# A change to a kernel

A Trainium2 kernel in raw Bass. Each change is traced through the code before it is run; then its result is given, and at the end why.

## The inputs

From the reference program:

~~~python
D_MODEL = 1024
BATCH = 1
SEQ = 1024
DEPTH = 1
DEC_BATCH = 8
DEC_SEQ = 16
PAST_LEN = 1024
CHUNK = 64
A_PAST_CHUNKS = 8
A_BAND = A_PAST_CHUNKS + 1
A_REACH = A_PAST_CHUNKS * CHUNK
N_HEADS_A = 8
HEAD_DIM_A = 64
WIDTH_A = N_HEADS_A * HEAD_DIM_A
REL_CLIP = 128
N_HEADS_B = 4
HEAD_DIM_B = 128
WIDTH_B = N_HEADS_B * HEAD_DIM_B
CONV_W = 4
B_CONV_DIM = 3 * WIDTH_B
N_HEADS_X = 4
HEAD_DIM_X = D_MODEL // N_HEADS_X
N_MEM = 256
D_FF = 2816
EPS = 1e-6
OFF_A = 0
OFF_B = OFF_A + 3 * WIDTH_A
OFF_Z = OFF_B + B_CONV_DIM
OFF_BETA = OFF_Z + WIDTH_B
OFF_DECAY = OFF_BETA + N_HEADS_B
OFF_GATE = OFF_DECAY + N_HEADS_B
N_IN = OFF_GATE + 2 * D_MODEL
kernel_name = 'hybrid_stream_band_attn_gated_delta_step'
~~~

The reference program's inputs, by name, type and shape:

~~~text
x_prompt: float32 [1, 1024, 1024]
x_sample: float32 [8, 16, 1024]
cache_a_k: float32 [1, 8, 512, 8, 64]
cache_a_v: float32 [1, 8, 512, 8, 64]
state_b_conv: float32 [1, 8, 3, 1536]
state_b_s: float32 [1, 8, 4, 128, 128]
cache_mem_k: float32 [1, 8, 256, 4, 256]
cache_mem_v: float32 [1, 8, 256, 4, 256]
mem_prompt: float32 [1, 256, 1024]
ffn1_norm: float32 [1, 1024]
ffn1_w_gate: float32 [1, 1024, 2816]
ffn1_w_up: float32 [1, 1024, 2816]
ffn1_w_down: float32 [1, 2816, 1024]
mix_norm: float32 [1, 1024]
w_in: float32 [1, 1024, 5640]
a_rel_bias: float32 [1, 8, 257]
b_conv_w: float32 [1, 4, 1536]
b_a_log: float32 [1, 4]
b_dt_bias: float32 [1, 4]
b_out_norm: float32 [1, 128]
w_branch_a: float32 [1, 512, 1024]
w_branch_b: float32 [1, 512, 1024]
w_mix_out: float32 [1, 1024, 1024]
xattn_norm: float32 [1, 1024]
mem_norm: float32 [1, 1024]
xattn_wq: float32 [1, 1024, 1024]
xattn_wk: float32 [1, 1024, 1024]
xattn_wv: float32 [1, 1024, 1024]
xattn_wo: float32 [1, 1024, 1024]
ffn2_norm: float32 [1, 1024]
ffn2_w_gate: float32 [1, 1024, 2816]
ffn2_w_up: float32 [1, 1024, 2816]
ffn2_w_down: float32 [1, 2816, 1024]
final_norm: float32 [1024]
~~~

## The kernel

This version passes the check below. Parts that the changes do not touch are left out, as marked.

~~~python
from contextlib import ExitStack
import numpy as np
import concourse.bass as bass
from concourse import mybir
F32 = mybir.dt.float32
F32R = mybir.dt.float32r
ALU = mybir.AluOpType
ACT = mybir.ActivationFunctionType
AX_X = mybir.AxisListType.X
P = 128
D = 1024
KD = D // P
SEQ = 1024
DB, DS = 8, 16
T = SEQ + DB * DS
NT_TILES = T // P
THIRD = T // 3
FF = 2816
NFF = FF // P
# ... lines 20 to 30 left out
NPS = 4
class Counter:
    def __init__(self, nc, ctx, name):
        self.sem = ctx.enter_context(nc.semaphore(name))
        self.base = 0
        self.at_stage = []
    def at(self, k):
        return self.base + k
# ... lines 39 to 42 left out
def last_use(j, turn):
    same = sharing(j, turn)
    at = same.index(j)
    return (0, same[at - 1]) if at else (1, same[-1])
def load_units(sp, k, first, turns, turn, at_turn=None, then=None):
# ... lines 48 to 60 left out
    if turns > 1:
        with sp.Fori(1, turns) as i:
# ... lines 63 to 67 left out
    for j in range(k.ahead):
        users = sharing(j, turn) or [turn - 1]
        sp.wait_ge(k.unit_split.sem, k.unit_split.at(turn * (turns - 1) + users[-1] + 1))
        sp.dma_start(k.w_raw[j][:, :], k.units[first + turns * turn + j]).then_inc(k.raw_landed[j].sem, 16)
def units_ahead(k):
    return min(RING, k.turn_sizes[k.phase + 1]) if k.phase + 1 < len(k.turn_sizes) else 0
def split_units(pool, k, turns, jobs, first=None, left=None):
    turn = len(jobs)
    first = first or jobs
    def one(i, j):
        s, same = slot(j, turn), sharing(j, turn)
        back, last = last_use(j, turn)
        if not (isinstance(i, int) and i < back):
            used = first if isinstance(i, int) else jobs
            pool.wait_ge(k.dense_done.sem, k.dense_done.at(jobs[-1] * i + (used[last] - jobs[-1] * back)))
        elif left:
            pool.wait_ge(k.dense_done.sem, k.dense_done.at(left[s]))
        pool.wait_ge(k.raw_landed[s].sem, k.raw_landed[s].at(16 * len(same) * i + 16 * (same.index(j) + 1)))
        pool.tensor_tensor(k.w_hi[s][:, :], k.w_raw[s][:, :], k.zero[:, 0:1].to_broadcast([P, D]), ALU.add)\
            .then_inc(k.unit_hi.sem, 1)
        pool.wait_ge(k.unit_hi.sem, k.unit_hi.at(turn * i + (j + 1)))
        pool.tensor_tensor(k.w_lo[s][:, :], k.w_raw[s][:, :], k.w_hi[s][:, :].bitcast(F32),
                           ALU.subtract).then_inc(k.unit_split.sem, 1)
    for j in range(turn):
        if j or not k.split_ahead:
            one(0, j)
    if turns > 1:
        with pool.Fori(1, turns) as i:
            for j in range(turn):
                one(i, j)
    k.split_ahead = units_ahead(k) > 0
    if k.split_ahead:
        users = sharing(0, turn)
        pool.wait_ge(k.dense_done.sem, k.dense_done.at(jobs[-1] * (turns - 1) + jobs[users[-1]]))
        pool.wait_ge(k.raw_landed[0].sem, k.raw_landed[0].at(16 * len(users) * turns + 16))
        pool.tensor_tensor(k.w_hi[0][:, :], k.w_raw[0][:, :], k.zero[:, 0:1].to_broadcast([P, D]), ALU.add)\
            .then_inc(k.unit_hi.sem, 1)
        pool.wait_ge(k.unit_hi.sem, k.unit_hi.at(turns * turn + 1))
        pool.tensor_tensor(k.w_lo[0][:, :], k.w_raw[0][:, :], k.w_hi[0][:, :].bitcast(F32),
                           ALU.subtract).then_inc(k.unit_split.sem, 1)
def product(pe, out, tiles, n0, n1, between=None):
    last = len(tiles) - 1
    for part in range(3):
        if part == 1 and between:
            between()
        for i, (wh, wl, xh, xl) in enumerate(tiles):
            mm = pe.matmul(out, wl if part == 2 else wh, (xl if part == 1 else xh)[:, n0:n1],
                           start=(part == 0 and i == 0), stop=(part == 2 and i == last))
    return mm
def units_done(k, turns, turn):
    for u in range(turn):
        k.raw_landed[slot(u, turn)].base += 16 * turns
    for sig in (k.unit_hi, k.unit_split):
        sig.base += turns * turn
    k.next_unit += turns * turn
    k.phase += 1
class Stage:
    def __init__(self, k, sync, gpsimd, tensor, scalar, vector):
        self.k, self.number, self.phase, self.first_unit = k, len(k.stages), k.phase, k.next_unit
        self.sync, self.gpsimd, self.tensor, self.scalar, self.vector = sync, gpsimd, tensor, scalar, vector
        for c in k.counters:
            c.at_stage.append(c.base)
        k.stages.append(self)
    def enter(self):
        k = self.k
        for c in k.counters:
            c.base = c.at_stage[self.number]
        k.phase, k.next_unit = self.phase, self.first_unit
        k.ahead = min(RING, k.turn_sizes[self.phase]) if 0 < self.phase < len(k.turn_sizes) else 0
        k.split_ahead = self.phase > 1
        return self
def run_stages(nc, *stages):
    with nc.Block() as block:
        @block.sync
        def _(sp):
            for s in stages:
                s.enter().sync(sp)
        @block.gpsimd
        def _(pool):
            for s in stages:
                s.enter().gpsimd(pool)
        @block.tensor
        def _(pe):
            for s in stages:
                s.enter().tensor(pe)
        @block.scalar
        def _(act):
            for s in stages:
                s.enter().scalar(act)
        @block.vector
        def _(dve):
            for s in stages:
                s.enter().vector(dve)
class Filler:
    PIECES = 3 * KD
    def __init__(self, main, units, plan, ahead=0):
        self.main, self.units, self.plan, self.ahead = main, units, plan, ahead
        self.count = 3 * units
        assert sum(plan) == self.count * self.PIECES, sum(plan)
    def jobs(self):
        return tuple(3 * (u + 1) for u in range(self.main + self.units))
    def products(self, k, pe, i, place, xh, xl):
        turn, per_turn = self.main + self.units, 3 * (self.main + self.units)
        first = sum(self.plan[:place])
        for m in range(first, first + self.plan[place]):
            g, r = 3 * self.main + m // self.PIECES, m % self.PIECES
            u, n, part, c = g // 3, g % 3, r // KD, r % KD
            if r == 0:
                if n == 0:
                    pe.wait_ge(k.unit_split.sem, k.unit_split.at(turn * i + (turn * self.ahead + u + 1)))
                pe.wait_ge(k.evacuated.sem, k.evacuated.at(per_turn * i + (per_turn * self.ahead + g + 1)))
            w = (k.w_lo if part == 2 else k.w_hi)[slot(u, turn)]
            mm = pe.matmul(k.ps[g % 2][:, 0:THIRD], w[:, c * P:(c + 1) * P],
                           (xl if part == 1 else xh)[:, c, n * THIRD:(n + 1) * THIRD], start=(r == 0),
                           stop=(r == self.PIECES - 1))
            if r == self.PIECES - 1:
                mm.then_inc(k.dense_done.sem, 1)
    def finished(self, place, places=1):
        a = sum(self.plan[:place])
        b = sum(self.plan[:place + places])
        return [3 * self.main + g for g in range(self.count) if a < (g + 1) * self.PIECES <= b]
def ffn_phase(nc, k, name, norm, x, xh, xl, work, tail, bias_rows=None, memory=None):
    turns = NFF // 2
    h_hi = nc.alloc_sbuf_tensor_at(name + "_h_hi", [P, 2, T], F32R, offset=work)
    h_lo = nc.alloc_sbuf_tensor_at(name + "_h_lo", [P, 2, T], F32R, offset=work + 8 * T)
    gate = nc.alloc_sbuf_tensor_at(name + "_gate", [P, 3, THIRD], F32, offset=work + 16 * T)
# ... lines 194 to 200 stand in the diff
    def sync(sp):
# ... lines 202 to 208 stand in the diff
        def turn(i):
            order = order_of(i)
            for g, (u, n) in enumerate(order):
                if n == 0:
                    pe.wait_ge(k.unit_split.sem, k.unit_split.at(6 * i + (u + 1)))
                if order is by_third and u == 0:
                    norm.wait_split(pe, n)
                if memory and isinstance(i, int) and i == 0:
                    memory.bank_free(pe, g)
                if g < NPS:
                    pe.wait_ge(k.x_added.sem, k.x_added.at(24 * i + (g + 1)))
                else:
                    u0, n0 = order[g - NPS]
                    if u0 % 2 == 0:
                        pe.wait_ge(k.gate_ready.sem, k.gate_ready.at(6 * i + (u0 // 2 * 3 + n0 + 1)))
                    else:
                        pe.wait_ge(k.gate_used.sem, k.gate_used.at(6 * i + (u0 // 2 * 3 + n0 + 1 + 3)))
                tiles = [(k.w_hi[u % RING][:, c * P:(c + 1) * P], k.w_lo[u % RING][:, c * P:(c + 1) * P],
                          xh[:, c, :], xl[:, c, :]) for c in range(KD)]
                mm = product(pe, k.ps[g % NPS][:, 0:THIRD], tiles, n * THIRD, (n + 1) * THIRD,
                             (lambda: norm.total(pe, 2)) if order is by_third and g == 2 else None)
                mm.then_inc(k.dense_done.sem, 1)
                if order is by_third and g == 1:
                    norm.sums(pe, 2)
                if memory and isinstance(i, int) and i == 0 and g == 0:
                    memory.turn_last(pe)
            g = 12
            pe.wait_ge(k.unit_split.sem, k.unit_split.at(6 * i + 6))
            for n in range(3):
                pe.wait_ge(k.h_ready.sem, k.h_ready.at(6 * i + (3 + n + 1)))
                for d in range(KD):
                    if g >= 12 + NPS:
                        pe.wait_ge(k.x_added.sem, k.x_added.at(24 * i + (g - 12 + 1)))
                    elif g == 12:
                        pe.wait_ge(k.gate_ready.sem, k.gate_ready.at(6 * i + 6))
                    else:
                        pe.wait_ge(k.gate_used.sem, k.gate_used.at(6 * i + (g - 13 + 4 + 3)))
                    tiles = [(k.w_hi[1 + c][:, d * P:(d + 1) * P], k.w_lo[1 + c][:, d * P:(d + 1) * P],
                              h_hi[:, c, :], h_lo[:, c, :]) for c in range(2)]
                    mm = product(pe, k.ps[g % NPS][:, 0:THIRD], tiles, n * THIRD, (n + 1) * THIRD)
                    mm.then_inc(k.dense_done.sem, 1)
                    g += 1
                    if isinstance(i, int) and i == LAST and n >= 1 and d == 4:
                        tail.sums(pe, n - 1)
                    if isinstance(i, int) and i == LAST and n >= 1 and d == 5:
                        tail.total(pe, n - 1)
        if memory:
            memory.norm_split(pe)
        turn(0)
        with pe.Fori(1, LAST) as i:
            turn(i)
        turn(LAST)
    def scalar(act):
        def turn(i):
            at = {un: g for g, un in enumerate(order_of(i))}
            for c in range(2):
                for n in range(3):
                    g = at[2 * c, n]
                    act.wait_ge(k.dense_done.sem, k.dense_done.at(JOBS * i + (g + 1)))
                    act.wait_ge(k.gate_used.sem, k.gate_used.at(6 * i + (3 * c + n + 1)))
                    act.activation(gate[:, n, :], k.ps[g % NPS][:, 0:THIRD], ACT.Silu)\
                        .then_inc(k.gate_ready.sem, 1)
        def third_added(n):
            act.wait_ge(k.x_added.sem, k.x_added.at(24 * LAST + NPS + 8 * (n + 1)))
        if memory:
            memory.norm_split(act)
        if bias_rows:
            bias_rows.load(act)
        if norm:
            norm.square(act, 2)
            norm.gather(act, 2)
            norm.root(act, 2)
            norm.upper(act, 2)
        if bias_rows:
            act.wait_ge(k.unit_split.sem, k.unit_split.at(3))
            bias_rows.store(act)
        turn(0)
        with act.Fori(1, turns) as i:
            turn(i)
        if bias_rows:
            bias_rows.stored(act)
        if memory:
            memory.stored(act)
        act.preload_act_table_set("natural_log_exp_and_others")
        third_added(0)
        tail.square(act, 0)
        tail.gather(act, 0)
        tail.root(act, 0)
        third_added(1)
        tail.square(act, 1)
        if tail.out is None:
            tail.upper(act, 0)
        tail.gather(act, 1)
        tail.root(act, 1)
    def vector(dve):
        def turn(i):
            at = {un: g for g, un in enumerate(order_of(i))}
            for c in range(2):
                for n in range(3):
                    g = at[2 * c + 1, n]
                    j = 3 * c + n
                    cols = slice(n * THIRD, (n + 1) * THIRD)
                    dve.wait_ge(k.dense_done.sem, k.dense_done.at(JOBS * i + (g + 1)))
                    dve.wait_ge(k.gate_ready.sem, k.gate_ready.at(6 * i + (j + 1)))
                    up = k.ps[g % NPS][:, 0:THIRD]
                    dve.tensor_tensor(hid[:, j % 2, :], up, gate[:, n, :], ALU.mult).then_inc(k.hid_made.sem, 1)
                    dve.tensor_tensor(h_hi[:, c, cols], up, gate[:, n, :], ALU.mult)\
                        .then_inc(k.gate_used.sem, 1)
                    dve.wait_ge(k.hid_made.sem, k.hid_made.at(6 * i + (j + 1)))
                    dve.wait_ge(k.gate_used.sem, k.gate_used.at(6 * i + (j + 1 + 3)))
                    dve.tensor_tensor(h_lo[:, c, cols], hid[:, j % 2, :], h_hi[:, c, cols].bitcast(F32),
                                      ALU.subtract).then_inc(k.h_ready.sem, 1)
            g = 12
            for n in range(3):
                for d in range(KD):
                    dve.wait_ge(k.dense_done.sem, k.dense_done.at(JOBS * i + (g + 1)))
                    xs = x[:, d, n * THIRD:(n + 1) * THIRD]
                    dve.scalar_tensor_tensor(out=xs, in0=k.ps[g % NPS][:, 0:THIRD], scalar=0.5, in1=xs,
                                             op0=ALU.mult, op1=ALU.add).then_inc(k.x_added.sem, 1)
                    g += 1
                    if isinstance(i, int) and i == LAST and 12 + 13 < g <= 12 + 21:
                        tail.scale_chunk(dve, 0, g - 26)
                        if g == 33 and tail.out is None:
                            tail.lower_both(dve, 0)
        if norm:
            norm.scale(dve, 2)
            norm.lower_both(dve, 2)
        if bias_rows:
            bias_rows.spread(dve)
        turn(0)
        with dve.Fori(1, LAST) as i:
            turn(i)
        turn(LAST)
    stage = Stage(k, sync, gpsimd, tensor, scalar, vector)
    units_done(k, turns, 6)
    if norm:
        norm.done()
    k.dense_done.base += JOBS * turns
    k.x_added.base += 24 * turns
    for sig in (k.gate_used, k.gate_ready, k.hid_made, k.h_ready):
        sig.base += 6 * turns
    return stage
class NormSignals:
    def __init__(self, k, name):
        self.nsq, self.ntotal = k.counter(name + "_squared"), k.counter(name + "_total")
        self.nparts, self.ngathered = k.counter(name + "_parts"), k.counter(name + "_gathered")
        self.nln, self.nrinv = k.counter(name + "_ln"), k.counter(name + "_rinv")
        self.nscaled, self.nhi = k.counter(name + "_scaled"), k.counter(name + "_upper")
        self.nsplit = [k.counter(f"{name}_lower{h}") for h in range(2)]
        self.nout = [k.counter(f"{name}_stored{b}") for b in range(2)]
class Norm:
    def __init__(self, nc, k, signals, name, x, gains, hi, lo, work, width, cols, squares_at,
                 rinv_at=None, out=None):
        self.k, self.s, self.x, self.gains, self.hi, self.lo, self.out = k, signals, x, gains, hi, lo, out
        self.nb, self.width = width // cols, cols
        self.tmp = nc.alloc_sbuf_tensor_at(name + "_tmp", [P, 2, KD, cols], F32, offset=work)
        self.rinv = nc.alloc_sbuf_tensor_at(name + "_rinv", [P, 2, cols], F32,
                                            offset=work + 8 * KD * cols if rinv_at is None else rinv_at)
        self.squares = nc.alloc_sbuf_tensor_at(name + "_squares", [P, KD, width], F32, offset=squares_at)
    def cols(self, n):
        return slice(n * self.width, (n + 1) * self.width)
    def square(self, act, n):
        s = self.s
        for h in range(2):
            c = slice(4 * h, 4 * h + 4)
            act.activation(self.squares[:, c, self.cols(n)], self.x[:, c, self.cols(n)], ACT.Square)\
                .then_inc(s.nsq.sem, 1)
    def sums(self, pe, n):
        k, s = self.k, self.s
        for c in range(KD):
            if c % 4 == 0:
                pe.wait_ge(s.nsq.sem, s.nsq.at(2 * n + c // 4 + 1))
            r = 32 * (c % 4)
            mm = pe.matmul(k.ps[4 + n][r:r + 32, 0:self.width], k.ones[:, 0:32], self.squares[:, c, self.cols(n)],
                           start=(c < 4), stop=(c >= 4), tile_position=(0, r))
        mm.then_inc(s.nparts.sem, 1)
    def total(self, pe, n):
        k, s = self.k, self.s
        pe.wait_ge(s.ngathered.sem, s.ngathered.at(n + 1))
        pe.matmul(k.ps[4 + n][:, 0:self.width], k.ones[:, :], self.rinv[:, n % 2, :], start=True, stop=True)\
            .then_inc(s.ntotal.sem, 1)
    def gather(self, act, n):
        k, s = self.k, self.s
        act.wait_ge(s.nparts.sem, s.nparts.at(n + 1))
        if n >= 2:
            act.wait_ge(s.nscaled.sem, s.nscaled.at(2 * (n - 1)))
        act.activation(self.rinv[:, n % 2, :], k.ps[4 + n][:, 0:self.width], ACT.Copy).then_inc(s.ngathered.sem, 1)
# ... lines 396 to 472 left out
def last_norm_phase(nc, k, norm):
# ... lines 474 to 484 left out
    def scalar(act):
        act.wait_ge(k.x_added.sem, k.x_added.at(NPS))
# ... lines 487 to 495 left out
class Core:
    def __init__(self, nc, ctx):
# ... lines 498 to 500 left out
        at = (nc.sbuf_base + 63) // 64 * 64
# ... lines 502 to 514 left out
        self.ps = [self.psum[:, b, :] for b in range(8)]
        self.raw_landed = [self.counter(f"raw_landed{s}") for s in range(RING)]
        self.unit_hi, self.unit_split = self.counter("unit_hi"), self.counter("unit_split")
        self.dense_done, self.evacuated = self.counter("dense_done"), self.counter("evacuated", 2)
        self.gate_ready, self.gate_used = self.counter("gate_ready"), self.counter("gate_used", 3)
        self.hid_made, self.h_ready = self.counter("hid_made"), self.counter("h_ready")
        self.x_added = self.counter("x_added", NPS)
# ... lines 522 to 625 left out
def attention_phase(nc, k, norm, decay, xh, xl, x, x_to, work):
    at = [work]
# ... lines 628 to 633 left out
    at[0] = work + 4 * KD * T
# ... lines 635 to 651 left out
    STEPS, SAMPLE, FULL = len(TILES), TILES.index(None), 4
# ... lines 653 to 666 left out
    def sync(sp):
        decay.load(sp)
        def store_x():
            sp.wait_ge(k.x_added.sem, k.x_added.at(NPS))
# ... lines 671 to 673 left out
    def gpsimd(pool):
        split_units(pool, k, PAIRS, filler.jobs(), (7, 8) + filler.jobs()[2:], (0, 0, 0))
    def tensor(pe):
# ... lines 677 to 753 left out
        def job(i, g, u, n, between=None):
# ... lines 755 to 759 left out
            product(pe, k.ps[g % ND][:, 0:THIRD], tiles, n * THIRD, (n + 1) * THIRD, between)\
                .then_inc(k.dense_done.sem, 1)
        def first_jobs():
            for n in range(3):
                norm.wait_split(pe, n)
                if n == 1:
                    pe.wait_ge(k.x_added.sem, k.x_added.at(NPS))
# ... lines 767 to 804 left out
    def scalar(act):
        def evacuate(i, g):
            act.wait_ge(k.dense_done.sem, k.dense_done.at(DONE * i + (g + 1)))
# ... lines 808 to 846 left out
        def take(i, g, u, n):
            act.wait_ge(k.dense_done.sem, k.dense_done.at(DONE * i + (g + 1)))
# ... lines 849 to 924 left out
        act.wait_ge(k.x_added.sem, k.x_added.at(NPS))
# ... lines 926 to 1061 left out
    for s_, n in ((k.dense_done, DONE), (k.evacuated, DONE), (k.v_turned, 2), (k.vn_ready, 2), (k.scored, STEPS),
# ... lines 1063 to 1085 left out
        at = [SBUF_END - 4 * (NM * P + DB) - 3 * 4 * KD * 8 - 32 * 3 - 736 - 3 * 160]
# ... lines 1087 to 1204 left out
def delta_phase(nc, k, decay, xh, xl, work):
    at = [work]
# ... lines 1207 to 1262 left out
    def gpsimd(pool):
        split_units(pool, k, HB, (3, 6, 9, 12))
# ... lines 1265 to 1415 left out
    def scalar(act):
        def evacuate(i, place):
            evacuate_these(i, filler.finished(place))
        def evacuate_these(i, products):
            for g in products:
                act.wait_ge(k.dense_done.sem, k.dense_done.at(12 * i + (g + 1)))
# ... lines 1422 to 1427 left out
        def silu_row(c, n, landed):
            act.wait_ge(k.pad_landed[c].sem, k.pad_landed[c].at(landed))
            act.activation(pad[:, c, :], pad[:, c, :], ACT.Silu).then_inc(k.silued.sem, 1)
# ... lines 1431 to 1449 left out
        def turn(i, final):
# ... lines 1451 to 1494 left out
            act.activation(z[:, :], z[:, :], ACT.Silu).then_inc(k.silued.sem, 1)
# ... lines 1496 to 1680 left out
    for sig, n in ((k.evacuated, 12), (k.dense_done, 12), (k.squared, 9), (k.lned, 9), (k.sq_summed, 9), (k.rooted, 9),
# ... lines 1682 to 1714 left out
def memory_phase(nc, k, own_norm, norm, xh, xl, work, end):
# ... lines 1716 to 1726 left out
    def gpsimd(pool):
        for j in range(UNITS):
            s = slot(j, UNITS)
            pool.wait_ge(k.unit_hi.sem, k.unit_hi.at(j + 1))
            if j >= RING:
                pool.wait_ge(k.dense_done.sem, k.dense_done.at(last_use(j, UNITS)[1] + 1))
            pool.tensor_tensor(k.w_lo[s][:, :], k.w_raw[s][:, :], k.w_hi[s][:, :].bitcast(F32), ALU.subtract)\
                .then_inc(k.unit_split.sem, 1)
    def tensor(pe):
# ... lines 1736 to 1744 left out
        for j in range(UNITS):
# ... lines 1746 to 1750 left out
            product(pe, k.ps[j % 2][:, 0:NMEM], tiles, 0, NMEM).then_inc(k.dense_done.sem, 1)
# ... lines 1752 to 1755 left out
    def scalar(act):
        def unit_upper(j):
            s = slot(j, UNITS)
            act.wait_ge(k.raw_landed[s].sem, k.raw_landed[s].at(16 * (sharing(j, UNITS).index(j) + 1)))
            if j >= RING:
                act.wait_ge(k.dense_done.sem, k.dense_done.at(last_use(j, UNITS)[1] + 1))
# ... lines 1762 to 1766 left out
        for j in range(UNITS + 1):
            if j + 2 < UNITS:
                unit_upper(j + 2)
            if j < UNITS:
                act.wait_ge(k.dense_done.sem, k.dense_done.at(j + 1))
# ... lines 1772 to 1793 left out
    for sig in (k.dense_done, k.evacuated, k.turned, k.pt_ready):
# ... lines 1795 to 1825 left out
def merge_phase(nc, k, sources, yh, yl, hi, lo, work, stage):
# ... lines 1827 to 1832 left out
    JOBS = len(order)
# ... lines 1834 to 1839 left out
    def gpsimd(pool):
        split_units(pool, k, 1, used_after(order, 2))
    def tensor(pe):
        for j, (m, n) in enumerate(order):
# ... lines 1844 to 1847 left out
            for ab in range(2):
# ... lines 1849 to 1852 left out
                product(pe, k.ps[2 * (j % 2) + ab][:, 0:THIRD], tiles, n * THIRD, (n + 1) * THIRD)\
                    .then_inc(k.dense_done.sem, 1)
    def scalar(act):
# ... lines 1856 to 1869 left out
        for j in range(JOBS):
            if j == RING:
                third_upper(act, k, st, yh, 2)
            if j + 1 < JOBS:
# ... lines 1874 to 1876 left out
            if j + 2 < JOBS:
                load(j + 2)
    def vector(dve):
        third_lower(dve, k, st, yh, yl, 0)
        third_lower(dve, k, st, yh, yl, 1)
        for j in range(JOBS):
            if j == RING:
                third_lower(dve, k, st, yh, yl, 2)
            dve.wait_ge(k.dense_done.sem, k.dense_done.at(2 * j + 2))
# ... lines 1886 to 1899 left out
    k.dense_done.base += 2 * JOBS
    for sig in (k.merged, k.gated, k.gate_sigmoid, k.merged_hi, k.merged_split):
        sig.base += JOBS
    for b in range(2):
        k.kv_slot[b].base += 16 * JOBS
    return stage
def residual_phase(nc, k, x, xh, xl, tail, sources=None, work=None, x_from=None):
# ... lines 1907 to 1918 left out
    def gpsimd(pool):
        split_units(pool, k, 1, used_after(order, 1))
    def tensor(pe):
        for j, (m, n) in enumerate(order):
# ... lines 1923 to 1930 left out
            product(pe, k.ps[j % NPS][:, 0:THIRD], tiles, n * THIRD, (n + 1) * THIRD,
                    (lambda: tail.total(pe, SUMMED[j - 1])) if j - 1 in SUMMED else None).then_inc(k.dense_done.sem, 1)
            if j in SUMMED:
                tail.sums(pe, SUMMED[j])
    def scalar(act):
# ... lines 1936 to 1945 left out
        for n in range(2):
            act.wait_ge(k.x_added.sem, k.x_added.at(NPS + 3 * BACK + RING * (n + 1)))
# ... lines 1948 to 1951 left out
        act.wait_ge(k.x_added.sem, k.x_added.at(NPS + 3 * KD))
    def vector(dve):
# ... lines 1954 to 1956 left out
        for j, (m, n) in enumerate(order):
            if sources and j == RING:
                third_lower(dve, k, st, xh, xl, 2)
            dve.wait_ge(k.dense_done.sem, k.dense_done.at(j + 1))
# ... lines 1961 to 1963 left out
            dve.tensor_tensor(xs, xs, k.ps[j % NPS][:, 0:THIRD], ALU.add).then_inc(k.x_added.sem, 1)
# ... lines 1965 to 1975 left out
    for sig in (k.dense_done, k.x_added):
        sig.base += len(order)
    return stage
def cross_phase(nc, k, norm, xh, xl, room1, room2):
    at = {1: room1, 2: room2}
# ... lines 1981 to 2000 left out
    def gpsimd(pool):
        split_units(pool, k, HX, (5, 6), None, (-1, 0, -2))
    def tensor(pe):
# ... lines 2004 to 2049 left out
        for g in range(6):
# ... lines 2051 to 2059 left out
            product(pe, k.ps[g % 2][:, 0:THIRD], tiles, n * THIRD, (n + 1) * THIRD,
                    (lambda: norm.total(pe, 2)) if g == 2 else None).then_inc(k.dense_done.sem, 1)
# ... lines 2062 to 2086 left out
    def scalar(act):
        def evacuate(i, g, ahead):
            u, n = (g // 3, g % 3) if ahead else (g % 2, g // 2)
            act.wait_ge(k.dense_done.sem, k.dense_done.at(6 * i + (6 * ahead + g + 1)))
# ... lines 2091 to 2211 left out
    for sig, n in ((k.dense_done, 6), (k.evacuated, 6), (k.scored, STEPS), (k.maxed, STEPS), (k.score_read, STEPS),
# ... lines 2213 to 2375 left out
~~~

## The check

Each version is built for the chip and then run in the instruction-level simulator with its race detector on. The run must end, and the outputs must be finite and agree with the reference within bounds. A version can fail by a data race, a semaphore race, a deadlock, NaN or inf, wrong values, a read of memory that it has not written, or a refusal by the build. The simulator fills memory that was never written with NaN and refuses most reads of bytes that still belong to an earlier tile.

## Change 1, to the kernel above

~~~diff
--- before.py
+++ after.py
@@ -194,7 +194,7 @@
     hid = nc.alloc_sbuf_tensor_at(name + "_hid", [P, 2, THIRD], F32, offset=work + 20 * T)
     JOBS = 36
     by_unit = [(u, n) for u in range(4) for n in range(3)]
-    by_third = [(u, n) for n in range(3) for u in range(2)] + by_unit[6:]
+    by_third = [(u, n) for n in range(3) for u in range(3)] + by_unit[9:]
     LAST = turns - 1
     def order_of(i):
         return by_third if norm and isinstance(i, int) and i == 0 else by_unit
@@ -202,7 +202,7 @@
         load_units(sp, k, k.next_unit, turns, 6)
     def gpsimd(pool):
         if norm:
-            split_units(pool, k, turns, (3, 6, 9, 12, 36, 36), (5, 6, 9, 12, 36, 36), (-1, 0, -2))
+            split_units(pool, k, turns, (3, 6, 9, 12, 36, 36), (7, 8, 9, 12, 36, 36), (-1, 0, -2))
         else:
             split_units(pool, k, turns, (3, 6, 9, 12, 36, 36), None, (-3, 0, -1))
     def tensor(pe):
~~~

### Trace

1. Hunk 1 alters `by_third`, the job order of the gate/up products on turn 0 when `norm` is given: units 0, 1 and 2 now go third by third, then unit 3. It touches the PSUM bank `g % NPS` of each job and the PE, ScalarE and VectorE waits derived from `order_of`. Hunk 2 alters `first` in `split_units` from (5, 6, 9, ...) to (7, 8, 9, ...), which gives the `dense_done` counts Pool waits for on turn 0.

2. The new list is g0 (0,0), g1 (1,0), g2 (2,0), g3 (0,1), g4 (1,1), g5 (2,1), g6 (0,2), g7 (1,2), g8 (2,2), g9 (3,0), g10 (3,1), g11 (3,2). It has 12 entries and each pair occurs once, so `JOBS = 36` and the later `g = 12` still hold.

3. Does hunk 2 match that order? Unit 0 ends at g6, which is count 7; unit 1 at g7, count 8; unit 2 at g8, count 9; unit 3 at g11, count 12. The down products read `k.w_hi[1 + c]` for units 4 and 5, consistent with a ring of three. Unit 3 then overwrites slot 0 after 7, unit 4 slot 1 after 8, unit 5 slot 2 after 9. The overwrites are ordered after the last readers.

4. Are the weights split before use? `if n == 0: pe.wait_ge(k.unit_split.sem, ...(u + 1))` meets unit 2 at g2 with count 3 and unit 3 at g9 with count 4. Unit 3's split needs `dense_done` 7, and g6 precedes g9, so this pair makes no cycle.

5. Do the norm hooks still fall right? `norm.wait_split(pe, n)` runs at g0, g3 and g6, before the first product of each third. `norm.sums(pe, 2)` follows g1 and `norm.total(pe, 2)` sits within g2. ScalarE's `norm.square` to `norm.upper` and VectorE's `norm.scale` and `norm.lower_both` all come before their `turn(0)`, and the sums and total that they need come from PE jobs before g3. Nothing in the printed lines ties them to g6.

6. Now the bank waits, with NPS = 4. Jobs g0 to g3 wait on `x_added` only. For the others, `u0, n0 = order[g - NPS]`:
 - g4 takes bank 0 from (0,0): `gate_ready` 1.
 - g5 takes bank 1 from (1,0): `gate_used` 0 + 0 + 1 + 3 = 4.
 - g6 takes bank 2 from (2,0): `gate_ready` 2 // 2 * 3 + 0 + 1 = 4.
 - g7 takes bank 3 from (0,1): `gate_ready` 2.
 The values are relative to the stage's base.

7. What brings `gate_ready` to 4? ScalarE loops `for c in range(2): for n in range(3)` with `g = at[2 * c, n]`:
 - (0,0): g0, waits `dense_done` 1, then `gate_ready` 1.
 - (0,1): g3, waits `dense_done` 4, then `gate_ready` 2.
 - (0,2): g6, waits `dense_done` 7, then `gate_ready` 3.
 - (2,0): g2, waits `dense_done` 3, then `gate_ready` 4.
 Thus bank 2 is emptied only by the fourth activation, and the third one waits for job g6 itself.

8. Can any other increment help? The printed increments of `gate_ready` and `dense_done` in this phase are ScalarE's activation and PE's products. Job g6 is the seventh product, and PE waits for `gate_ready` 4 before issuing it, so `dense_done` stops at 6. ScalarE's queue is strict FIFO, as the Trainium skill's PSUM page states, so (2,0) cannot pass the blocked (0,2). The initial 3 belongs to `gate_used`, not to `gate_ready`.

9. Does execution get that far? g4 needs `gate_ready` 1, which g0 supplies. g5 needs `gate_used` 4: VectorE's first pass reads (1,0) at g1 with `dense_done` 2 and `gate_ready` 1, so it arrives. VectorE's second pass, (1,1) at g4, also completes with `gate_ready` 2; its third, (1,2) at g7, needs `dense_done` 8 and then blocks. Pool's unit 3 waits for `dense_done` 7 and stops as well.

10. Under the former order the same place worked: (0,2) was g4 and reused bank 0 after `gate_ready` 1, while (2,0) was g6 and reused the bank of (0,1) with `gate_ready` 2. Later turns use `by_unit`, where unit 2 follows all of unit 0, so no such inversion arises. The call with `norm` is in left-out lines, but the parameter and its branches show it is used.

11. Weighing: the slot bookkeeping of hunk 2 agrees with the order, and no race stands out. The cycle is certain on every schedule: PE at g6 waits for `gate_ready` 4, and ScalarE waits for g6 before making `gate_ready` 3. The forecast is a deadlock on turn 0 of the phase with `norm`.

Verdict before the run: it deadlocks (chance of passing: 3 in 100).

### Result

The version deadlocked.

~~~text
DeadlockException: Deadlock detected!
simulate(): machine quiescent with 40 timeline(s) still parked — deadlock:
  core 0 I-14122: parked on SemWait { wait: SyncWait { sync_type: semaphore, id: 105, ant_name: Some("dense_done"), wait_mode: sem_ge_imm, wait_value: Some(671), wait_reg: None }, receive_overhead_ns: 8 }
  core 0 I-15028: parked on SemWait { wait: SyncWait { sync_type: semaphore, id: 107, ant_name: Some("gate_ready"), wait_mode: sem_ge_imm, wait_value: Some(70), wait_reg: None }, receive_overhead_ns: 29 }
~~~

## Trying a fix

Steps 7 and 8 found this. ScalarE is parked on `dense_done` 671, base 664 plus 7; PE on `gate_ready` 70, base 66 plus 4. ScalarE must take the gate products in job order on turn 0, with PE's and VectorE's `gate_ready` counts following the same order.

~~~diff
--- before.py
+++ after.py
@@ -199,4 +199,6 @@
     def order_of(i):
         return by_third if norm and isinstance(i, int) and i == 0 else by_unit
+    def gates_of(i):
+        return {un: r for r, un in enumerate([un for un in order_of(i) if un[0] % 2 == 0])}
     def sync(sp):
         load_units(sp, k, k.next_unit, turns, 6)
@@ -221,5 +223,5 @@
                     u0, n0 = order[g - NPS]
                     if u0 % 2 == 0:
-                        pe.wait_ge(k.gate_ready.sem, k.gate_ready.at(6 * i + (u0 // 2 * 3 + n0 + 1)))
+                        pe.wait_ge(k.gate_ready.sem, k.gate_ready.at(6 * i + (gates_of(i)[u0, n0] + 1)))
                     else:
                         pe.wait_ge(k.gate_used.sem, k.gate_used.at(6 * i + (u0 // 2 * 3 + n0 + 1 + 3)))
@@ -262,11 +264,10 @@
         def turn(i):
             at = {un: g for g, un in enumerate(order_of(i))}
-            for c in range(2):
-                for n in range(3):
-                    g = at[2 * c, n]
-                    act.wait_ge(k.dense_done.sem, k.dense_done.at(JOBS * i + (g + 1)))
-                    act.wait_ge(k.gate_used.sem, k.gate_used.at(6 * i + (3 * c + n + 1)))
-                    act.activation(gate[:, n, :], k.ps[g % NPS][:, 0:THIRD], ACT.Silu)\
-                        .then_inc(k.gate_ready.sem, 1)
+            for u, n in gates_of(i):
+                g, c = at[u, n], u // 2
+                act.wait_ge(k.dense_done.sem, k.dense_done.at(JOBS * i + (g + 1)))
+                act.wait_ge(k.gate_used.sem, k.gate_used.at(6 * i + (3 * c + n + 1)))
+                act.activation(gate[:, n, :], k.ps[g % NPS][:, 0:THIRD], ACT.Silu)\
+                    .then_inc(k.gate_ready.sem, 1)
         def third_added(n):
             act.wait_ge(k.x_added.sem, k.x_added.at(24 * LAST + NPS + 8 * (n + 1)))
@@ -310,5 +311,5 @@
                     cols = slice(n * THIRD, (n + 1) * THIRD)
                     dve.wait_ge(k.dense_done.sem, k.dense_done.at(JOBS * i + (g + 1)))
-                    dve.wait_ge(k.gate_ready.sem, k.gate_ready.at(6 * i + (j + 1)))
+                    dve.wait_ge(k.gate_ready.sem, k.gate_ready.at(6 * i + (gates_of(i)[2 * c, n] + 1)))
                     up = k.ps[g % NPS][:, 0:THIRD]
                     dve.tensor_tensor(hid[:, j % 2, :], up, gate[:, n, :], ALU.mult).then_inc(k.hid_made.sem, 1)
~~~

ScalarE now takes (2,0) at g2 second, so g6 needs only `gate_ready` 2. Its slot of `gate` is free after VectorE's (1,0), `gate_used` 4, which needs g1 alone. Every later bank wait names an earlier job, and (2,2) stays sixth for g12. Later turns keep their counts. The risk is a left-out helper, such as `memory.bank_free`, that assumes the former job order; that looks small. Chance of passing: 88 in 100.

The patched version passed the check.

The pass confirms that the cycle is gone in the simulator; the patched version was not run on a chip. It cures the fault, keeps the new order, and now holds (0,1) behind (2,0). No run tested a hunk alone. "ScalarE is parked" is unproven: Pool waits for 671 too. "Must" is too strong: moving (2,0) alone ahead of (0,2), with the counts to match, suffices. "Needs g1 alone" is false: VectorE's (1,0) also needs `gate_ready` 1, from g0.

## Why change 1 failed

The deciding rule: a semaphore that counts completions releases a bank only when the consumer engine has passed everything earlier in its own loop. A wait for the bank's next user must not stand among those. ScalarE's strict FIFO queue comes from the Trainium skill's PSUM page. Before the change, (0,2) was g4 and (2,0) was g6, so loop order and job order agreed. The waits stand in the program, so a chip would hang too (not run).

The trace in hindsight. Steps 6 to 8 decided it and hold, as do step 9's values 1, 4 and 2. Step 3's "consistent with a ring of three" rests on the value of `RING`, which stands in left-out lines, and step 5 on unprinted parts of the norm helpers. The result settles that the stall is reached and that waits for those two values are among the parked ones; it does not tell the third activation's wait from Pool's in step 9, which has the same value. The patched version keeps hunk 2's counts (7, 8, 9, 12) and passes, so the doubts over `RING` and the norm helpers close for the simulator.

To carry over. When a job order is changed and a semaphore counts events by a formula, recompute the consumer engine's own loop order against the new job order. A bank's release must not stand behind a wait for a job that needs that bank.
